# A change to a kernel

A Trainium2 kernel in Tile. Each change is traced through the code before it is run; then its result is given, and at the end why.

## The inputs

From the reference program:

~~~python
D_MODEL = 1024
BATCH = 1
SEQ = 1024
DEPTH = 2
DEC_BATCH = 8
DEC_SEQ = 16
PAST_LEN = 512
CHUNK = 64
A_WIDTH = 256
A_GROUPS = 4
A_GDIM = A_WIDTH // A_GROUPS
A_CHUNK = 128
B_HEADS = 4
B_DK = 64
B_DV = 64
B_KWIDTH = B_HEADS * B_DK
B_WIDTH = B_HEADS * B_DV
C_HEADS = 8
C_KV_HEADS = 2
C_REP = C_HEADS // C_KV_HEADS
C_HEAD_DIM = 64
C_WIDTH = C_HEADS * C_HEAD_DIM
C_KV_WIDTH = C_KV_HEADS * C_HEAD_DIM
WINDOW = 128
WIN_CHUNKS = WINDOW // CHUNK
CACHE_ROWS = min(WINDOW, PAST_LEN)
ROPE_DIM = C_HEAD_DIM // 4
ROPE_THETA = 500000.0
MIX_WIDTH = A_WIDTH + B_WIDTH + C_WIDTH
IN_SIZES = (A_WIDTH, A_WIDTH, A_WIDTH, B_KWIDTH, B_KWIDTH, B_WIDTH, B_WIDTH, C_WIDTH, C_KV_WIDTH, C_KV_WIDTH, C_WIDTH)
IN_WIDTH = sum(IN_SIZES)
DEEPNORM_ALPHA = (2 * DEPTH) ** 0.25
DEEPNORM_BETA = (8 * DEPTH) ** -0.25
LN_EPS = 1e-5
RMS_EPS = 1e-6
kernel_name = "hybrid_stream_gmlp_hgrn2_swa_step"
_drawn_inputs = setup_inputs
def setup_inputs(seed: int = 0) -> dict:
    key = jax.random.key(seed)
    ks = jax.random.split(key, 16)
    nrm = jax.random.normal
    f32 = jnp.float32
    return {
        "x_prompt": nrm(ks[0], (BATCH, SEQ, D_MODEL), f32),
        "x_sample": nrm(ks[1], (DEC_BATCH, DEC_SEQ, D_MODEL), f32),
        "cache_k": nrm(ks[2], (DEPTH, DEC_BATCH, CACHE_ROWS, C_KV_HEADS, C_HEAD_DIM), f32),
        "cache_v": nrm(ks[3], (DEPTH, DEC_BATCH, CACHE_ROWS, C_KV_HEADS, C_HEAD_DIM), f32),
        "state_hgrn": 0.5 * nrm(ks[4], (DEPTH, DEC_BATCH, B_HEADS, B_DK, B_DV), f32),
        "w_in": nrm(ks[5], (DEPTH, D_MODEL, IN_WIDTH), f32) * D_MODEL ** -0.5,
        "ln_v_g": 1.0 + 0.02 * nrm(ks[6], (DEPTH, A_WIDTH), f32),
        "ln_v_b": 0.02 * nrm(ks[7], (DEPTH, A_WIDTH), f32),
        "w_s": nrm(ks[8], (DEPTH, A_GROUPS, A_CHUNK, A_CHUNK), f32) * A_CHUNK ** -0.5,
        "b_s": 1.0 + 0.02 * nrm(ks[9], (DEPTH, A_GROUPS, A_CHUNK), f32),
        "lb_param": 0.1 * nrm(ks[10], (DEPTH, B_KWIDTH), f32),
        "norm_b_g": 1.0 + 0.02 * nrm(ks[11], (DEPTH, B_DV), f32),
        "sinks": 0.5 * nrm(ks[12], (DEPTH, C_HEADS), f32),
        "w_out": nrm(ks[13], (DEPTH, MIX_WIDTH, D_MODEL), f32) * (MIX_WIDTH ** -0.5) * DEEPNORM_BETA,
        "ln_g": 1.0 + 0.02 * nrm(ks[14], (DEPTH, D_MODEL), f32),
        "ln_b": 0.02 * nrm(ks[15], (DEPTH, D_MODEL), f32),
    }
def setup_inputs(seed=0):
    import zlib
    import numpy as np
    out = dict(_drawn_inputs(seed))
    spreads = {}
    factors = {'cache_k': 2.711,
     'state_hgrn': 2.893,
     'ln_v_g': 7.674,
     'ln_v_b': 7.883,
     'b_s': 27.216,
     'norm_b_g': 23.945,
     'sinks': 64.0}
    for name, (base, spread) in spreads.items():
        noise = np.random.default_rng([zlib.crc32(name.encode()), seed]).standard_normal(out[name].shape)
        drawn = base * np.exp(spread * noise) if base else spread * noise
        out[name] = __import__('jax').numpy.asarray(drawn.astype(out[name].dtype))
    for name, factor in factors.items():
        out[name] = (out[name] * factor).astype(out[name].dtype)
    return out
~~~

## The kernel

This version passes the check below.

~~~python
import numpy as np
from contextlib import ExitStack
import concourse.bass as bass
import concourse.tile as tile
from concourse import mybir
from concourse._compat import with_exitstack
F32 = mybir.dt.float32
F32R = mybir.dt.float32r
BF16 = mybir.dt.bfloat16
U32 = mybir.dt.uint32
AF = mybir.ActivationFunctionType
ALU = mybir.AluOpType
AX = mybir.AxisListType
PSUM = bass.MemoryType.PSUM
DRAM = bass.MemoryType.DRAM
DEPTH = 2
D = 1024
P = 128
CB = 256
ALPHA = float((2 * DEPTH) ** 0.25)
LN_EPS = 1e-5
RMS_EPS = 1e-6
TINY = float(2.0 ** -60)
NWST = 2
WDVE = (3,)
NB1 = 3
NC4 = 3
GROUPS = ((0, 1, 2), (3, 4, "s"), (5, 6, 7))
SG = 1
LEVELS = (32, 16, 8, 4)
_O = {}
_off = 0
for _n, _w in (("idn", 128), ("bo", 128), ("mAp", 128), ("mAs", 128), ("m4", 128), ("cos", 144), ("sin", 144),
               ("bo2", 2), ("par", 2), ("mh", 8), ("rmp", 128), ("rms", 128)):
    _O[_n] = (_off, _w)
    _off += _w
NCONST = _off
def _constants():
    c = np.zeros((128, NCONST), np.float32)
    def put(n, a):
        o, w = _O[n]
        c[:, o:o + w] = a
    j = np.arange(128)[:, None]
    i = np.arange(128)[None, :]
    put("idn", np.eye(128))
    put("bo", (j // 64 == i // 64))
    put("mAp", (j // 64 == i // 64) & (i // 8 > j // 8))
    put("mAs", (j // 16 == i // 16) & (i // 8 > j // 8))
    put("m4", (j // 8 == i // 8) & (i // 4 > j // 4))
    inv = np.power(500000.0, -np.arange(0, 16, 2) / 16.0).astype(np.float32)
    pos = np.concatenate([512 + np.tile(np.arange(16), 8), np.arange(1024)]).astype(np.float32)
    ang = (pos[:, None] * inv[None, :]).astype(np.float32).astype(np.float64)
    cos, sin = np.cos(ang), np.sin(ang)
    lay = lambda a: a.reshape(9, 128, 16).transpose(1, 0, 2).reshape(128, 144)
    put("cos", lay(np.concatenate([cos, cos], 1)))
    put("sin", lay(np.concatenate([-sin, sin], 1)))
    put("bo2", (j // 64 == np.arange(2)[None]) / 256.0)
    put("par", (j // 16 % 2 == np.arange(2)[None]))
    put("mh", -0.5)
    t = np.arange(128)
    put("rmp", (t % 64 != 0)[None])
    put("rms", (t % 16 != 0)[None])
    return c
@with_exitstack
def body(ctx: ExitStack, tc: tile.TileContext, A, O, cst):
    nc = tc.nc
    act, dve, pool, pe = nc.scalar, nc.vector, nc.gpsimd, nc.tensor
    kp = ctx.enter_context(tc.tile_pool(name="kp", bufs=1))
    sp = ctx.enter_context(tc.tile_pool(name="sp", bufs=1))
    ps_mm = ctx.enter_context(tc.tile_pool(name="ps_mm", bufs=2, space=PSUM))
    ps_ax = ctx.enter_context(tc.tile_pool(name="ps_ax", bufs=6, space=PSUM))
    dp = ctx.enter_context(tc.tile_pool(name="dp", bufs=1, space=DRAM))
    uid = [0]
    def T(tag, shape, bufs, dt=F32):
        uid[0] += 1
        return sp.tile(shape, dt, tag=tag, bufs=bufs, name=f"{tag}_{uid[0]}")
    def K(name, shape, dt=F32):
        return kp.tile(shape, dt, tag=name, name=name)
    def MM(shape):
        uid[0] += 1
        return ps_mm.tile(shape, F32, tag="mm", name=f"mm_{uid[0]}")
    def AXT(shape):
        uid[0] += 1
        return ps_ax.tile(shape, F32, tag="ax", name=f"ax_{uid[0]}")
    def copy(o, i):
        return act.activation(o, i, AF.Copy)
    rings = {}
    def acquire(tag, bufs, *writers):
        r = rings.setdefault(tag, [0, []])
        r[0] += 1
        k = r[0] - 1 - bufs
        if k >= 0:
            for w in writers:
                tc.add_manual_dep(w.ins, r[1][k].ins.name, mybir.DependencyInfo(
                    mybir.DependencyClass.NoSync, mybir.DependencyReason.SCHED_ONLY), reason="ring order")
    def release(tag, ins, n=1):
        rings[tag][1] += [ins] * n
    def tt(e, o, a, b, op):
        return e.tensor_tensor(o, a, b, op=op)
    def split(hi, lo, src, lo_eng):
        w = copy(hi, src)
        tt(lo_eng, lo, src, hi.bitcast(F32), ALU.subtract)
        return w
    ct = K("ct", [P, NCONST])
    nc.sync.dma_start(ct[:, 0:P], cst[:, 0:P])
    def C(n):
        o, w = _O[n]
        return ct[:, o:o + w]
    idn, bo, m4 = C("idn"), C("bo"), C("m4").bitcast(U32)
    bo2, par, mh = C("bo2"), C("par"), C("mh")
    cosT = C("cos").rearrange("p (t c) -> p t c", c=16)
    sinT = C("sin").rearrange("p (t c) -> p t c", c=16)
    mrow = K("mrow", [1, 320], BF16)
    dve.memset(mrow[:, 0:64], 1.0)
    dve.memset(mrow[:, 64:128], 0.0)
    dve.memset(mrow[:, 128:192], 1.0)
    dve.memset(mrow[:, 192:320], -1e30)
    m_lo, m_hi, m_neg = mrow[:, 0:128], mrow[:, 64:192], mrow[:, 192:320]
    sinkP = K("sinkP", [P, DEPTH, 8])
    nsinkP = K("nsinkP", [P, DEPTH, 8])
    sinkG = K("sinkG", [64, DEPTH, 2])
    sinkS = K("sinkS", [64, DEPTH, 2, 2])
    nsinkS = K("nsinkS", [64, DEPTH, 2, 2])
    lbt = K("lbt", [P, 2, DEPTH])
    lbm, lbe = K("lbm", [P, 2]), K("lbe", [P, 2, DEPTH])
    lbd, lb, lbo = K("lbd", [P, 2]), K("lb", [P, 2]), K("lbo", [P, 2])
    def params():
        nc.sync.dma_start(ct[:, P:], cst[:, P:])
        nc.sync.dma_start(sinkP.rearrange("p l h -> p (l h)"),
                          A["sinks"].rearrange("l h -> (l h)").partition_broadcast(P))
        dve.tensor_scalar(nsinkP, sinkP, -1.0, None, ALU.mult)
        for r in range(4):
            for l in range(DEPTH):
                nc.sync.dma_start(sinkG[r * 16:(r + 1) * 16, l, :].unsqueeze(2),
                                  A["sinks"][l].rearrange("(g r) -> g r", r=4)[:, r:r + 1].partition_broadcast(16))
        for b in range(2):
            dve.tensor_copy(sinkS[:, :, b, :], sinkG)
        dve.tensor_scalar(nsinkS, sinkS, -1.0, None, ALU.mult)
        for l in range(DEPTH):
            nc.sync.dma_start(lbt[:, :, l], A["lb_param"][l].rearrange("(q p) -> p q", p=P))
        tt(dve, lbm, lbt[:, :, 0], lbt[:, :, 1], ALU.max)
        tt(dve, lbe, lbt, lbm.unsqueeze(2).to_broadcast([P, 2, DEPTH]), ALU.subtract)
        act.activation(lbe, lbe, AF.Exp)
        tt(dve, lbd, lbe[:, :, 0], lbe[:, :, 1], ALU.add)
        dve.reciprocal(lbd, lbd)
        tt(dve, lb, lbe[:, :, 1], lbd, ALU.mult)
        dve.tensor_scalar(lbo, lb, -1.0, 1.0, ALU.mult, ALU.add)
    x1 = dp.tile([9 * P, D], F32, tag="x1", name="x1")
    def xrows(l, t):
        if l > 0:
            i = 0 if t == "s" else t + 1
            return x1[i * P:(i + 1) * P, :]
        return A["x_sample"].rearrange("b t d -> (b t) d") if t == "s" else A["x_prompt"][0, t * P:(t + 1) * P, :]
    def yrows(l, t):
        if l + 1 < DEPTH:
            i = 0 if t == "s" else t + 1
            return x1[i * P:(i + 1) * P, :]
        return O["y_sample"].rearrange("b t d -> (b t) d") if t == "s" else O["y_prompt"][0, t * P:(t + 1) * P, :]
    lay = {l: {} for l in range(DEPTH)}
    def setup_out(l):
        d = lay[l]
        for n, k in (("ln_g", "lng"), ("ln_b", "lnb")):
            d[k] = T(k, [P, D], 1)
            nc.sync.dma_start(d[k], A[n][l].partition_broadcast(P))
    def setup_b(l):
        d = lay[l]
        ng = T("ng", [P, 1], 2)
        for h in range(2):
            nc.sync.dma_start(ng[h * 64:(h + 1) * 64, :], A["norm_b_g"][l].unsqueeze(1))
        dve.tensor_scalar(ng, ng, 0.25, None, ALU.mult)
        S = T("S", [P, 2, 64], 2)
        acquire("S", 1, dve.memset(S, 0.0))
        d["ng"], d["S"] = ng, S
    def setup_a(l):
        d = lay[l]
        for n, k in (("ln_v_g", "vg"), ("ln_v_b", "vb")):
            d[k] = T(k, [P, 256], 1)
            nc.sync.dma_start(d[k], A[n][l].partition_broadcast(P))
        bsP, bsS = T("bsP", [P, 4], 2), T("bsS", [P, 4], 2)
        nc.sync.dma_start(bsP, A["b_s"][l].rearrange("g i -> i g"))
        for b in range(8):
            nc.sync.dma_start(bsS[b * 16:(b + 1) * 16, :], A["b_s"][l][:, 0:16].rearrange("g i -> i g"))
        d["bsP"], d["bsS"] = bsP, bsS
        d["raw"] = []
        raw = T("kvt", [P, 4, P], 1)
        acquire("kvt", 1, nc.sync.dma_start(raw, A["w_s"][l].rearrange("g i j -> i g j")))
        yield
        wsP, wsS = T("wsP", [P, 4, P], 1), T("wsS", [P, 4, P], 1)
        d["wsP"], d["wsS"] = wsP, wsS
        ps = AXT([P, 4, P])
        for g in range(4):
            tr = pe.transpose(ps[:, g, :], raw[:, g, :], idn)
        release("kvt", tr)
        copy(wsP, ps)
        dve.memset(wsP[64:128, :, 0:64], 0.0)
        raw = T("kvt", [P, 4, P], 1)
        acquire("kvt", 1, pool.memset(raw, 0.0))
        for b in range(8):
            s = slice(b * 16, (b + 1) * 16)
            nc.sync.dma_start(raw[s, :, s], A["w_s"][l][:, 0:16, 0:16].rearrange("g i j -> i g j"))
        yield
        ps = AXT([P, 4, P])
        for g in range(4):
            tr = pe.transpose(ps[:, g, :], raw[:, g, :], idn)
        release("kvt", tr)
        copy(wsS, ps)
    order = [(l, g) for l in range(DEPTH) for g in range(3)]
    IN_COLS = (2304, 1792, 2048, 1024, 768, 1280, 1536, 256, 2560, 2816, 0, 512)
    wlist = []
    for n, (l, g) in enumerate(order):
        for b, c in enumerate(IN_COLS):
            wlist.append((A["w_in"][l], c))
            if b == 2 and n > 0:
                wlist += [(A["w_out"][order[n - 1][0]], cb * CB) for cb in range(4)]
    wlist += [(A["w_out"][order[-1][0]], cb * CB) for cb in range(4)]
    wq = []
    wpos = [0]
    def issue_w():
        if wpos[0] >= len(wlist):
            return
        src, c0 = wlist[wpos[0]]
        wpos[0] += 1
        with tc.high_priority(offset=4000):
            wh, wl = T("wh", [P, 8, CB], 2, F32R), T("wl", [P, 8, CB], 2, F32R)
            for kk in range(4):
                st = T("wst", [P, 2, CB], NWST)
                nc.sync.dma_start(st, src[kk * 256:(kk + 1) * 256, c0:c0 + CB].rearrange("(k p) n -> p k n", p=P))
                split(wh[:, 2 * kk:2 * kk + 2, :], wl[:, 2 * kk:2 * kk + 2, :], st, dve if kk in WDVE else pool)
        wq.append((wh, wl))
    def next_w():
        w = wq.pop(0)
        issue_w()
        return w
    lanes = {"C": [], "B": [], "X": []}
    def step(name):
        lane = lanes[name]
        if lane:
            try:
                next(lane[0])
            except StopIteration:
                lane.pop(0)
                step(name) if name != "X" else None
    def drain(*names):
        while any(lanes[n] for n in names):
            for n in names:
                step(n)
    def tick():
        for n in ("C", "B", "X"):
            for _ in range(rate.get(n, 1)):
                step(n)
    rate = {}
    def prod(out, lh, ll, rh, rl):
        n = 0
        for a, b in ((lh, rh), (ll, rh), (lh, rl)):
            for k in range(8):
                pe.matmul(out, a(k), b(k), start=n == 0, stop=n == 23)
                n += 1
    def tok_major(w, x, tt_, evac):
        ps = MM([P, CB])
        prod(ps, lambda k: x[0][:, k, tt_ * P:(tt_ + 1) * P], lambda k: x[1][:, k, tt_ * P:(tt_ + 1) * P],
             lambda k: w[0][:, k, :], lambda k: w[1][:, k, :])
        evac(ps)
        tick()
    def feat_major(w, x, u, evac):
        ps = MM([P, 384])
        prod(ps, lambda k: w[0][:, k, u * P:(u + 1) * P], lambda k: w[1][:, k, u * P:(u + 1) * P],
             lambda k: x[0][:, k, :], lambda k: x[1][:, k, :])
        evac(ps)
        tick()
    def silu2(ps, n, out=None):
        t = T("tanh", [P, 384], 1)[:, 0:n]
        act.activation(t, ps, AF.Tanh, scale=0.5)
        out = t if out is None else out
        dve.scalar_tensor_tensor(out, t, 1.0, ps, ALU.add, ALU.mult)
        return out
    def rstd(out, var, eps):
        dve.tensor_scalar(out, var, eps, None, ALU.add)
        pool.tensor_tensor(out, out, mh[:, :out.shape[-1]], op=ALU.pow)
    kT = K("kT", [P, 4, 2, P], F32R)
    xh, xl = K("xh", [P, 8, 384], F32R), K("xl", [P, 8, 384], F32R)
    mixh, mixl = K("mixh", [P, 8, 384], F32R), K("mixl", [P, 8, 384], F32R)
    x, mix = (xh, xl), (mixh, mixl)
    def load_x(l, tiles):
        r = []
        for t in tiles:
            xr = T("xrow", [P, D], 3)
            nc.sync.dma_start(xr, xrows(l, t))
            r.append(xr)
        return r
    def build_x(xr, tl):
        for hf in range(2):
            ps = AXT([P, 4, P])
            for k in range(4):
                pe.transpose(ps[:, k, :], xr[:, (4 * hf + k) * P:(4 * hf + k + 1) * P], idn)
            o = (slice(None), slice(4 * hf, 4 * hf + 4), slice(tl * P, (tl + 1) * P))
            split(xh[o], xl[o], ps, dve)
    def rope(l, t, qk):
        ti = 0 if t == "s" else t + 1
        a, b = T("otmp", [P, 10, 16], 1), T("rot", [P, 10, 16], 1)
        cb = cosT[:, ti:ti + 1, :].to_broadcast([P, 10, 16])
        s0 = sinT[:, ti:ti + 1, 0:8].to_broadcast([P, 10, 8])
        s1 = sinT[:, ti:ti + 1, 8:16].to_broadcast([P, 10, 8])
        tt(dve, a, qk[:, :, 0:16], cb, ALU.mult)
        tt(dve, b[:, :, 0:8], qk[:, :, 8:16], s0, ALU.mult)
        tt(dve, b[:, :, 8:16], qk[:, :, 0:8], s1, ALU.mult)
        tt(dve, qk[:, :, 0:16], a, b, ALU.add)
        if t == "s":
            nc.sync.dma_start(O["new_k_sample"][l].rearrange("b t g d -> (b t) g d"), qk[:, 8:10, :])
        elif t == 7:
            nc.sync.dma_start(O["new_k_prompt"][l, 0], qk[:, 8:10, :])
    def qk_split(qk):
        qhl = T("c4", [P, 8, 2, 64], NC4, F32R)
        acquire("c4", NC4, split(qhl[:, :, 0, :], qhl[:, :, 1, :], qk[:, 0:8, :], dve))
        kd = T("kd", [P, 2, 2, 2, 64], 1, F32R)
        acquire("kd", 1, split(kd[:, :, 0], kd[:, :, 1], qk[:, 8:10, :].unsqueeze(2).to_broadcast([P, 2, 2, 64]), dve))
        return qhl, kd
    def k_transpose(kd):
        ps = AXT([P, 4, P])
        for c in range(4):
            tr = pe.transpose(ps[:, c, :], kd[:, c // 2, c % 2].rearrange("p a d -> p (a d)").bitcast(F32), idn)
        release("kd", tr)
        return ps
    def transposes(qhl, kd, slot, smp):
        copy(kT[:, :, slot, :], k_transpose(kd))
        qT = T("qT", [P, 8, P], 1, F32R)
        for hf in range(2):
            ps = AXT([P, 4, P])
            for h in range(4):
                tr = pe.transpose(ps[:, h, :], qhl[:, 4 * hf + h].rearrange("p a d -> p (a d)").bitcast(F32), idn)
            if smp:
                copy(qT.rearrange("p h t -> p (h t)").rearrange("p (b h i) -> p h b i", h=8, i=16)[:, 4 * hf:4 * hf + 4],
                     ps.rearrange("p h (b i) -> p h b i", i=16))
            else:
                copy(qT[:, 4 * hf:4 * hf + 4, :], ps)
        release("c4", tr)
        return qT
    def scores(l, t, g, qT):
        first, so = t == 0, t % 2
        sl = slice(so * P, (so + 1) * P) if first else slice(0, 256)
        m = T("sm", [P, 20], 12)
        mx, nM, rs, es, rc = (m[:, 4 * i:4 * i + 4] for i in range(5))
        pss = []
        for j in range(2):
            ps = AXT([P, 2, 256])
            pss.append(ps)
            for hh in range(2):
                for c in range(2):
                    kk = kT[:, 2 * g + c, so, :] if first else kT[:, 2 * g + c, :, :].rearrange("p s k -> p (s k)")
                    pe.matmul(ps[:, hh, sl], qT[:, 4 * g + 2 * j + hh, :], kk, start=hh + c == 0, stop=False)
            pe.matmul(ps[:, :, so * P + 64:so * P + 128], m_lo, m_neg, start=False, stop=first)
            if not first:
                pe.matmul(ps[:, :, (1 - so) * P:(1 - so) * P + 64], m_hi, m_neg, start=False, stop=True)
            dve.tensor_reduce(mx[:, 2 * j:2 * j + 2], ps[:, :, sl], AX.X, ALU.max)
        gs = slice(4 * g, 4 * g + 4)
        dve.scalar_tensor_tensor(nM, mx, -0.125, nsinkP[:, l, gs], ALU.mult, ALU.min)
        tt(dve, es, sinkP[:, l, gs], nM, ALU.add)
        pt = T("c4", [P, 4, 256], NC4)
        acquire("c4", NC4, *[act.activation(pt[:, h, sl], pss[h // 2][:, h % 2, sl], AF.Exp, bias=nM[:, h:h + 1],
                                            scale=0.125, accum_out=rs[:, h:h + 1]) for h in range(4)])
        act.activation(es, es, AF.Exp)
        tt(dve, es, es, rs, ALU.add)
        dve.reciprocal(rc, es)
        for h in range(4):
            dve.tensor_scalar(pt[:, h, sl], pt[:, h, sl], rc[:, h:h + 1], None, ALU.mult)
        return pt
    def p_transpose(pt, b, last):
        ps = AXT([P, 4, P])
        for h in range(4):
            tr = pe.transpose(ps[:, h, :], pt[:, h, b * P:(b + 1) * P], idn)
        ph, pl = T("php", [P, 4, P], 4, F32R), T("php", [P, 4, P], 4, F32R)
        acquire("php", 4, split(ph, pl, ps, dve))
        acquire("php", 4)
        if last:
            release("c4", tr)
        return ph, pl
    def attend(g, pso, vv, pp, first, last, oT):
        for n in range(2):
            mm = pe.matmul(pso.rearrange("p h t -> p (h t)"), vv[:, g].rearrange("p a d -> p (a d)"),
                           pp[n].rearrange("p h t -> p (h t)"), start=first and n == 0, stop=last and n == 1)
        release("php", mm, 2)
        if not last:
            return
        po = pso.rearrange("p (r two) t -> p r two t", two=2)
        tmp = T("otmp", [P, 2, P], 1)
        copy(tmp[0:64], po[64:128, :, 0, :])
        copy(tmp[64:128], po[0:64, :, 1, :])
        tt(dve, oT[0:64, 2 * g:2 * g + 2, :], po[0:64, :, 0, :], tmp[0:64], ALU.add)
        tt(dve, oT[64:128, 2 * g:2 * g + 2, :], po[64:128, :, 1, :], tmp[64:128], ALU.add)
    def lane_c(l, tiles, qks, vhl, vprev, vraw, oT):
        todo = [(tl, t) for tl, t in enumerate(tiles) if t != "s"]
        nt = len(todo)
        smp = nt < 3
        blocks = []
        for n, (tl, t) in enumerate(todo):
            for g in range(2):
                bs = [(1 - t % 2, vhl[tl - 1] if tl else vprev)] if t else []
                blocks.append((n, tl, t, g, bs + [(t % 2, vhl[tl])]))
        pre = qk_split(qks[todo[0][0]])
        yield
        qT = transposes(*pre, todo[0][1] % 2, False)
        yield
        pts, pps, pso = {}, {}, {}
        sgen = None
        for k in range(2 * len(blocks) + 4):
            u, ph = divmod(k, 2)
            if u >= 2 and u - 2 < len(blocks):
                n, tl, t, g, bs = blocks[u - 2]
                if ph == 0:
                    pso[u - 2] = AXT([P, 4, P])
                if ph < len(bs):
                    attend(g, pso[u - 2], bs[ph][1], pps.pop((u - 2, ph)), ph == 0, ph == len(bs) - 1,
                           oT[:, :, tl * P:(tl + 1) * P])
            if u >= 1 and u - 1 < len(blocks):
                bs = blocks[u - 1][4]
                if ph < len(bs):
                    pps[(u - 1, ph)] = p_transpose(pts[u - 1], bs[ph][0], ph == len(bs) - 1)
            if ph == 0 and u < len(blocks):
                n, tl, t, g, bs = blocks[u]
                pts[u] = scores(l, t, g, qT)
                if g == 0:
                    pre = qk_split(qks[todo[n + 1][0]]) if n + 1 < nt else (qk_split(qks[2]) if smp else None)
            if ph == 1 and u < len(blocks) and blocks[u][3] == 1:
                n = blocks[u][0]
                if n + 1 < nt:
                    qT = transposes(*pre, todo[n + 1][1] % 2, False)
                elif smp:
                    sgen = attn_sample(l, pre, oT[:, :, 2 * P:3 * P], vraw)
                    next(sgen)
            elif sgen is not None:
                next(sgen)
            yield
        if sgen is not None:
            yield from sgen
    def attn_sample(l, pre, oT, vown):
        qT = transposes(*pre, 1, True).rearrange("p h t -> p (h t)")
        ld = {}
        def load_k(bp):
            ckr = T("ckr", [P, 2, 2, 64], 1)
            nc.sync.dma_start(ckr.rearrange("p b g d -> p b (g d)"),
                              A["cache_k"][l, 2 * bp:2 * bp + 2].rearrange("b r g d -> r b (g d)"))
            return ckr
        def load_v(bp):
            cvr = T("cvr", [P, 4, 64], 1)
            nc.sync.dma_start(cvr.rearrange("p (b g) d -> p b (g d)", b=2),
                              A["cache_v"][l, 2 * bp:2 * bp + 2].rearrange("b r g d -> r b (g d)"))
            vnr = T("vnr", [16, 4, 64], 1)
            for b in range(2):
                r0 = (2 * bp + b) * 16
                nc.sync.dma_start(vnr[:, 2 * b:2 * b + 2, :].rearrange("p g d -> p (g d)"), vown[r0:r0 + 16, :])
            return cvr, vnr
        def k_split(ckr, b):
            kdc = T("kd", [P, 2, 2, 2, 64], 1, F32R)
            acquire("kd", 1, split(kdc[:, :, 0], kdc[:, :, 1], ckr[:, b].unsqueeze(2).to_broadcast([P, 2, 2, 64]), dve))
            return kdc
        ckr = load_k(0)
        yield
        psn = AXT([64, 8, 2, 16])
        for b in range(8):
            for g in range(2):
                for c in range(2):
                    pe.matmul(psn[:, b, g, :], qT[:, b * 128 + g * 64:b * 128 + g * 64 + 64],
                              kT[:, 2 * g + c, 1, b * 16:(b + 1) * 16], start=c == 0, stop=c == 1)
        sn = T("sn", [64, 16, 16], 1)
        copy(sn, psn.rearrange("p b g k -> p (b g) k"))
        mxn = T("mxn", [64, 16], 1)
        dve.tensor_reduce(mxn, sn, AX.X, ALU.max)
        kd = k_split(ckr, 0)
        yield
        kTc, pts, pcs, vs = {}, {}, {}, {}
        NB = 4
        for k in range(2 * NB + 6):
            u, ph = divmod(k, 2)
            if ph == 0 and 0 <= u - 3 < NB:
                bp = u - 3
                vc, vn, pc, pw = pcs.pop(bp)
                pso = AXT([P, 4, 64])
                for n in range(4):
                    vv = vc[:, n].rearrange("p a d -> p (a d)")
                    vw = vn[:, n].rearrange("p a d -> p (a d)")
                    for q, (a, b) in enumerate(((vv, pc[:, 0, n]), (vv, pc[:, 1, n]), (vw, pw[:, 0, n]),
                                                (vw, pw[:, 1, n]))):
                        mm = pe.matmul(pso[:, n, :], a, b, start=q == 0, stop=q == 3)
                release("php", mm, 4)
                po = pso.rearrange("p (b g) (r two t) -> p b (g r) two t", b=2, two=2, t=16)
                tmp = T("otmp", [P, 2, 4, 16], 1)
                for b in range(2):
                    bs = slice((2 * bp + b) * 16, (2 * bp + b + 1) * 16)
                    copy(tmp[0:64, b], po[64:128, b, :, 0, :])
                    copy(tmp[64:128, b], po[0:64, b, :, 1, :])
                    tt(dve, oT[0:64, :, bs], po[0:64, b, :, 0, :], tmp[0:64, b], ALU.add)
                    tt(dve, oT[64:128, :, bs], po[64:128, b, :, 1, :], tmp[64:128, b], ALU.add)
            if ph == 0 and 0 <= u - 2 < NB:
                bp = u - 2
                pt = pts.pop(bp)
                psc = AXT([P, 4, 64])
                for n in range(4):
                    pe.transpose(psc[:, n, :], pt[:, n, 0:128], idn[0:64, 0:64])
                psw = AXT([16, 4, 64])
                for n in range(4):
                    tr = pe.transpose(psw[:, n, :], pt[:, n, 128:144], idn[0:64, 0:64])
                release("c4", tr)
                cvr, vnr = vs.pop(bp)
                vc = T("php", [P, 4, 2, 64], 4, F32R)
                acquire("php", 4, split(vc[:, :, 0, :], vc[:, :, 1, :], cvr, dve))
                vn = T("php", [16, 4, 2, 64], 4, F32R)
                acquire("php", 4, split(vn[:, :, 0, :], vn[:, :, 1, :], vnr, dve))
                pc = T("php", [P, 2, 4, 64], 4, F32R)
                acquire("php", 4, split(pc[:, 0], pc[:, 1], psc, dve))
                pw = T("php", [16, 2, 4, 64], 4, F32R)
                acquire("php", 4, split(pw[:, 0], pw[:, 1], psw, dve))
                pcs[bp] = (vc, vn, pc, pw)
            if ph == 0 and 0 <= u - 1 < NB:
                bp = u - 1
                ps = AXT([64, 4, P])
                for b in range(2):
                    for g in range(2):
                        q0 = (2 * bp + b) * 128 + g * 64
                        for c in range(2):
                            mm = pe.matmul(ps[:, 2 * b + g, :], qT[:, q0:q0 + 64], kTc[bp][:, b, 2 * g + c, :],
                                           start=c == 0, stop=c == 1)
                release("c4", mm)
                m = T("sm", [64, 24], 12)
                mx, nM, rs, es, dn, rc = (m[:, 4 * i:4 * i + 4] for i in range(6))
                sk = sinkS[:, l].rearrange("p b g -> p (b g)")
                dve.tensor_reduce(mx, ps, AX.X, ALU.max)
                tt(dve, mx, mx, mxn[:, 4 * bp:4 * bp + 4], ALU.max)
                dve.scalar_tensor_tensor(nM, mx, -0.125, nsinkS[:, l].rearrange("p b g -> p (b g)"), ALU.mult, ALU.min)
                tt(dve, es, sk, nM, ALU.add)
                act.activation(es, es, AF.Exp)
                pt = T("c4", [64, 4, 144], NC4)
                nb = nM.unsqueeze(2)
                w0 = dve.scalar_tensor_tensor(pt[:, :, 0:128], ps, 0.125, nb.to_broadcast([64, 4, 128]), ALU.mult,
                                              ALU.add)
                w1 = dve.scalar_tensor_tensor(pt[:, :, 128:144], sn[:, 4 * bp:4 * bp + 4, :], 0.125,
                                              nb.to_broadcast([64, 4, 16]), ALU.mult, ALU.add)
                acquire("c4", NC4, w0, w1)
                act.activation(pt, pt, AF.Exp)
                dve.tensor_reduce(rs, pt, AX.X, ALU.add)
                tt(dve, dn, rs, es, ALU.add)
                dve.reciprocal(rc, dn)
                tt(dve, pt, pt, rc.unsqueeze(2).to_broadcast([64, 4, 144]), ALU.mult)
                pts[bp] = pt
                vs[bp] = load_v(bp)
            if u < NB:
                if ph == 0:
                    kTc[u] = T("c4", [P, 2, 4, P], NC4, F32R)
                wr = copy(kTc[u][:, ph], k_transpose(kd))
                if ph == 0:
                    acquire("c4", NC4, wr)
                    kd = k_split(ckr, 1)
                    if u + 1 < NB:
                        ckr = load_k(u + 1)
                elif u + 1 < NB:
                    kd = k_split(ckr, 0)
            yield
    def blk(a, s):
        return a.rearrange("p c (n s) -> p c n s", s=s)
    def dv(a, dl, base=0):
        o = {1: 256, 2: 448, 3: 576}[dl] - base
        return a[:, o:o + 64 * (4 - dl)].rearrange("p (c n s) -> p c n s", c=2, s=4 - dl)
    def hpre(t, tl, q2, kk, G):
        sl = slice(tl * P, (tl + 1) * P)
        smp = t == "s"
        levels = LEVELS[2:] if smp else LEVELS
        nl = len(levels)
        CH = 16 if smp else 64
        Gt, qt, kt = G[:, :, sl], q2[:, :, sl], kk[:, :, sl]
        X, F = T("X", [P, 4, 2, P], 1), T("F", [P, 640], 1)
        QG, D0 = (T(k, [P, 2, P], 1) for k in ("EG", "D0"))
        KD = F[:, 0:256].rearrange("p (c t) -> p c t", c=2)
        gl = blk(Gt, CH)[:, :, :, CH - 1:CH]
        tt(dve, F[:, 0:256].rearrange("p (c n s) -> p c n s", c=2, s=CH), gl.to_broadcast([P, 2, P // CH, CH]),
           blk(Gt, CH), ALU.subtract)
        g4, q4, k4 = blk(Gt, 4), blk(qt, 4), blk(kt, 4)
        for dl in (1, 2, 3):
            tt(dve, dv(F, dl), g4[:, :, :, dl:], g4[:, :, :, 0:4 - dl], ALU.subtract)
        act.activation(F, F, AF.Exp)
        act.activation(QG, Gt, AF.Exp)
        EG = T("egl", [P, 2, P // CH], 2)
        dve.tensor_copy(EG, blk(QG, CH)[:, :, :, CH - 1])
        xw = []
        for li, s in enumerate(levels):
            gv, xv = blk(Gt, 2 * s), blk(X[:, li], 2 * s)
            M = gv[:, :, :, s - 1:s].to_broadcast([P, 2, P // (2 * s), s])
            xw.append(tt(dve, xv[:, :, :, 0:s], M, gv[:, :, :, 0:s], ALU.subtract))
            xw.append(tt(dve, xv[:, :, :, s:], gv[:, :, :, s:], M, ALU.subtract))
        acquire("X", 1, *xw)
        act.activation(X[:, 0:nl], X[:, 0:nl], AF.Exp)
        tt(pool, KD, kt, KD, ALU.mult)
        for li, s in enumerate(levels):
            xv = blk(X[:, li], 2 * s)
            tt(pool, xv[:, :, :, 0:s], xv[:, :, :, 0:s], blk(kt, 2 * s)[:, :, :, 0:s], ALU.mult)
            tt(dve, xv[:, :, :, s:], xv[:, :, :, s:], blk(qt, 2 * s)[:, :, :, s:], ALU.mult)
        tt(pool, D0, qt, kt, ALU.mult)
        for dl in (1, 2, 3):
            tt(pool, dv(F, dl), dv(F, dl), k4[:, :, :, 0:4 - dl], ALU.mult)
            tt(dve, dv(F, dl), dv(F, dl), q4[:, :, :, dl:], ALU.mult)
        tt(pool, QG, qt, QG, ALU.mult)
        return X, F, D0, EG, QG, KD
    def lane_b(l, tiles, q2, kk, G, zb, vts):
        d = lay[l]
        hs = [(h, slice((h % 2) * 64, (h % 2) * 64 + 64), h // 2) for h in range(4)]
        pre = hpre(tiles[0], 0, q2, kk, G)
        fin = None
        yield
        for tl, t in enumerate(tiles):
            X, F, D0, EG, QG, KD = pre
            smp = t == "s"
            vt = vts[tl]
            sl = slice(tl * P, (tl + 1) * P)
            pst = AXT([P, 4, P])
            for c in range(2):
                pe.transpose(pst[:, c, :], KD[:, c, :], idn)
                pe.transpose(pst[:, 2 + c, :], vt[:, c * P:(c + 1) * P], idn)
            kvt = T("kvt", [P, 4, P], 1)
            acquire("kvt", 1, copy(kvt, pst))
            KDt, vT = kvt[:, 0:2, :].rearrange("p c t -> p (c t)"), kvt[:, 2:4, :]
            i8 = 0 if smp else 2
            psA = [AXT([P, 2, 2, P]) for _ in range(2)]
            def xx(h, li, s):
                return X[(h % 2) * 64:(h % 2) * 64 + 64, li, h // 2, s]
            for c in range(2):
                for lv in range(2):
                    for u in range(2):
                        f = xx(2 * c + u, i8 + lv, slice(0, P))
                        mm = pe.matmul(psA[u][:, c, lv, :], f, f, start=True, stop=True)
            if not smp:
                for h in range(4):
                    for a in range(4):
                        j, i = slice(32 * a, 32 * a + 16), slice(32 * a + 16, 32 * a + 32)
                        pe.matmul(psA[h % 2][j, h // 2, 0, i], xx(h, 1, j), xx(h, 1, i), start=True, stop=True)
                    for a in range(2):
                        j, i = slice(64 * a, 64 * a + 32), slice(64 * a + 32, 64 * a + 64)
                        mm = pe.matmul(psA[h % 2][j, h // 2, 0, i], xx(h, 0, j), xx(h, 0, i), start=True, stop=True)
            release("X", mm)
            AT = T("AT", [P, 4, P], 1)
            mA = C("mAs" if smp else "mAp")
            for u in range(2):
                au = AT.rearrange("p (c u) t -> p u c t", u=2)[:, u]
                tt(dve, au, psA[u][:, :, 0, :], mA.unsqueeze(1).to_broadcast([P, 2, P]), ALU.mult)
                dve.copy_predicated(au, m4.unsqueeze(1).to_broadcast([P, 2, P]), psA[u][:, :, 1, :])
            if fin is not None:
                fin()
            yield
            psd, pse = AXT([P, 2, P]), AXT([P, 384])
            pe.matmul(psd, bo, D0, start=True, stop=True)
            pe.matmul(pse, bo, F[:, 256:640], start=True, stop=True)
            dirc = T("t1b", [P, 2, P], NB1)
            v4, dd4 = blk(vT, 4), blk(dirc, 4)
            tt(dve, dirc, psd, vT, ALU.mult)
            for dl in (1, 2, 3):
                tt(dve, dv(F, dl), dv(pse, dl, 256), v4[:, :, :, 0:4 - dl], ALU.mult)
            for dl in (1, 2, 3):
                tt(pool, dd4[:, :, :, dl:4], dd4[:, :, :, dl:4], dv(F, dl), ALU.add)
            if smp:
                st = T("X", [P, 8, 2, 64], 1)
                sld = []
                for b in range(8):
                    ld = nc.sync.dma_start(st[:, b], A["state_hgrn"][l, b].rearrange("(c u) k v -> (u k) c v", u=2))
                    sld.append(ld)
                acquire("X", 1, *sld)
            yield
            pso = AXT([P, 2, P])
            for h, hp, c in hs:
                pe.matmul(pso[hp, c, :], vt[:, h * 64:(h + 1) * 64], AT[:, h, :], start=c == 0, stop=False)
            if smp:
                for b in range(8):
                    bs = slice(b * 16, (b + 1) * 16)
                    for h, hp, c in hs:
                        pe.matmul(pso[hp, c, bs], st[hp, b, c, :], QG[hp, c, bs], start=False, stop=b == 7 and c == 1)
                vm = F[:, 0:512].rearrange("p (u c) -> p u c", u=2)
                for u in range(2):
                    dve.tensor_scalar(vm[:, u, :], vt, par[:, u:u + 1], None, ALU.mult)
            else:
                psks = []
                for ch in range(2):
                    psk = AXT([P, 2, 64])
                    psks.append(psk)
                    rows = slice(64 * ch, 64 * ch + 64)
                    for h, hp, c in hs:
                        mk = pe.matmul(psk[hp, c, :], KDt[rows, h * 64:(h + 1) * 64], vt[rows, h * 64:(h + 1) * 64],
                                  start=True, stop=True)
                release("kvt", mk)
                def inter(ch):
                    cs = slice(64 * ch, 64 * ch + 64)
                    S = d["S"]
                    for h, hp, c in hs:
                        pe.matmul(pso[hp, c, cs], S[hp, c, :], QG[hp, c, cs], start=False, stop=ch == 1 and c == 1)
                    Sn = T("S", [P, 2, 64], 2)
                    for c in range(2):
                        up = dve.scalar_tensor_tensor(Sn[:, c, :], S[:, c, :], EG[:, c, ch:ch + 1],
                                                      psks[ch][:, c, :], ALU.mult, ALU.add)
                    if t == 7 and ch == 1:
                        release("S", up)
                    d["S"] = Sn
                inter(0)
            yield
            if smp:
                for q in range(4):
                    psk = AXT([P, 2, 2, 64])
                    for b2 in range(2):
                        b = 2 * q + b2
                        rows = slice(32 * q, 32 * q + 32)
                        for h, hp, c in hs:
                            mk = pe.matmul(psk[hp, b2, c, :], KDt[rows, h * 64:(h + 1) * 64],
                                           vm[rows, b2, h * 64:(h + 1) * 64], start=True, stop=True)
                    for b2 in range(2):
                        b = 2 * q + b2
                        for c in range(2):
                            up = dve.scalar_tensor_tensor(st[:, b, c, :], st[:, b, c, :], EG[:, c, b:b + 1],
                                                          psk[:, b2, c, :], ALU.mult, ALU.add)
                release("X", up)
                release("kvt", mk)
                for b in range(8):
                    nc.sync.dma_start(O["new_hgrn_sample"][l, b].rearrange("(c u) k v -> (u k) c v", u=2), st[:, b])
            else:
                inter(1)
                if t == 7:
                    nc.sync.dma_start(O["new_hgrn_prompt"][l, 0].rearrange("(c u) k v -> (u k) c v", u=2), d["S"])
            o = T("t1b", [P, 2, P], NB1)
            tt(dve, o, pso, dirc, ALU.add)
            sq = T("t1b", [P, 2, P], NB1)
            tt(dve, sq, o, o, ALU.mult)
            if tl < 2:
                pre = hpre(tiles[tl + 1], tl + 1, q2, kk, G)
            yield
            psm = AXT([P, 4])
            for c in range(2):
                pe.matmul(psm[:, 2 * c:2 * c + 2], sq[:, c, :], bo2, start=True, stop=True)
            r4 = T("sm", [P, 4], 12)
            rstd(r4, psm, RMS_EPS)
            rx = T("t1b", [P, 4, 64], NB1)
            dve.tensor_copy(rx, r4.unsqueeze(2).to_broadcast([P, 4, 64]))
            yield
            def fin(o=o, rx=rx, sl=sl):
                psr = AXT([P, 2, P])
                for c in range(2):
                    pe.transpose(psr[:, c, :], rx[:, 2 * c:2 * c + 2, :].rearrange("p h v -> p (h v)"), idn)
                tt(dve, o, psr, o, ALU.mult)
                dve.scalar_tensor_tensor(o, o, d["ng"][:, 0:1], zb[:, :, sl], ALU.mult, ALU.mult)
                split(mix[0][:, 2:4, sl], mix[1][:, 2:4, sl], o, pool)
        yield
        fin()
    def lane_a(l, g, v3, u3):
        d = lay[l]
        runs = [(0, 2, "P"), (2, 3, "S")] if g == SG else [(0, 3, "P")]
        for q in range(2):
            ps = AXT([P, 2, 3, 64])
            for a, b, m in runs:
                for e in range(2):
                    gg = 2 * q + e
                    pe.matmul(ps[:, e, a:b, :], d["ws" + m][:, gg, :], v3[:, a:b, gg * 64:(gg + 1) * 64],
                              start=True, stop=True)
            for a, b, m in runs:
                for e in range(2):
                    gg = 2 * q + e
                    cs = slice(gg * 64, (gg + 1) * 64)
                    dve.scalar_tensor_tensor(u3[:, a:b, cs], ps[:, e, a:b, :], d["bs" + m][:, gg:gg + 1], u3[:, a:b, cs],
                                             ALU.add, ALU.mult)
        yield
        yield
        for c in range(2):
            ps = AXT([P, 384])
            for tl in range(3):
                pe.transpose(ps[:, tl * P:(tl + 1) * P], u3[:, tl, c * P:(c + 1) * P], idn)
            split(mix[0][:, c, :], mix[1][:, c, :], ps, dve)
    def out_proj(l, tiles):
        d = lay[l]
        if "lng" not in d:
            setup_out(l)
        ys = load_x(l, tiles)
        sts = [T("lst", [P, 4, 6], 3) for _ in tiles]
        for cb in range(4):
            w = next_w()
            for tl, t in enumerate(tiles):
                cs = slice(cb * CB, (cb + 1) * CB)
                def ev(ps):
                    dve.scalar_tensor_tensor(ys[tl][:, cs], ys[tl][:, cs], ALPHA, ps, ALU.mult, ALU.add)
                    dve.bn_stats(sts[tl][:, cb, :], ys[tl][:, cs])
                    if cb == 3:
                        out_norm(l, t, ys[tl], sts[tl])
                tok_major(w, mix, tl, ev)
    def out_norm(l, t, y, st):
        d = lay[l]
        mv = T("sm", [P, 4], 12)
        dve.bn_aggr(mv[:, 0:2], st.rearrange("p a b -> p (a b)"))
        rstd(mv[:, 2:3], mv[:, 1:2], LN_EPS)
        dve.scalar_tensor_tensor(y, y, mv[:, 0:1], d["lng"], ALU.subtract, ALU.mult)
        dve.scalar_tensor_tensor(y, y, mv[:, 2:3], d["lnb"], ALU.mult, ALU.add)
        nc.sync.dma_start(yrows(l, t), y)
    ctx.enter_context(tc.manual_schedule(engines={mybir.EngineType.PE}))
    xrs = load_x(0, GROUPS[0])
    issue_w()
    params()
    pending = None
    vprev = None
    for tl in range(3):
        build_x(xrs[tl], tl)
    for n, (l, g) in enumerate(order):
        tiles = GROUPS[g]
        if g == 0:
            setup_b(l)
        d = lay[l]
        qks = [T("qk", [P, 10, 64], 3) for _ in tiles]
        vhl = [T("vhl", [P, 2, 2, 64], 4, F32R) if t != "s" else None for t in tiles]
        vraw = T("vraw", [P, 128], 1) if g > 0 else None
        w = next_w()
        for tl, t in enumerate(tiles):
            def ev(ps):
                dve.tensor_copy(qks[tl][:, 8:10, :], ps[:, 0:128].rearrange("p (g d) -> p g d", g=2))
                v = ps[:, 128:256].rearrange("p (g d) -> p g d", g=2)
                if t != "s":
                    split(vhl[tl][:, :, 0, :], vhl[tl][:, :, 1, :], v, dve)
                if t in ("s", 7):
                    copy(vraw, ps[:, 128:256])
                    dst = O["new_v_sample"][l].rearrange("b t g d -> (b t) (g d)") if t == "s" else \
                        O["new_v_prompt"][l, 0].rearrange("r g d -> r (g d)")
                    nc.sync.dma_start(dst, vraw)
            tok_major(w, x, tl, ev)
        for qb in range(2):
            w = next_w()
            for tl, t in enumerate(tiles):
                def ev(ps):
                    copy(qks[tl][:, 4 * qb:4 * qb + 4, :], ps.rearrange("p (h d) -> p h d", h=4))
                    if qb == 1:
                        rope(l, t, qks[tl])
                tok_major(w, x, tl, ev)
        drain("B", "X")
        oT = T("oT", [P, 4, 384], 1)
        lanes["C"].append(lane_c(l, tiles, qks, vhl, vprev, vraw, oT))
        vprev = vhl[2] if g != SG else vhl[1]
        if pending is not None:
            out_proj(*pending)
        if g == 0:
            lanes["X"].append(setup_a(l))
        fr, q2, kk, G, zb = (T("t3k", [P, 2, 384], 5) for _ in range(5))
        w = next_w()
        for u in range(2):
            feat_major(w, x, u, lambda ps: copy(fr[:, u, :], ps))
        act.activation(fr, fr, AF.Sigmoid)
        if l > 0:
            for u in range(2):
                dve.tensor_scalar(fr[:, u, :], fr[:, u, :], lbo[:, u:u + 1], lb[:, u:u + 1], ALU.mult, ALU.add)
        dve.tensor_scalar(kk, fr, -1.0, 1.0, ALU.mult, ALU.add)
        dve.tensor_scalar(fr, fr, 1.0, TINY, ALU.min, ALU.max)
        act.activation(fr, fr, AF.Ln)
        for u in range(2):
            for tl, t in enumerate(tiles):
                ts = slice(tl * P, (tl + 1) * P)
                dve.tensor_tensor_scan(G[:, u, ts], C("rms" if t == "s" else "rmp"), fr[:, u, ts], 0.0, ALU.mult, ALU.add)
        w = next_w()
        for u in range(2):
            feat_major(w, x, u, lambda ps: silu2(ps, 384, q2[:, u, :]))
        vts = [T("vt", [P, 256], 3) for _ in range(3)]
        w = next_w()
        for tl in range(3):
            tok_major(w, x, tl, lambda ps: copy(vts[tl], ps))
        lanes["B"].append(lane_b(l, tiles, q2, kk, G, zb, vts))
        w = next_w()
        for u in range(2):
            feat_major(w, x, u, lambda ps: silu2(ps, 384, zb[:, u, :]))
        v3 = T("t3k", [P, 3, 256], 5)
        w = next_w()
        mv = T("sm", [P, 3, 2], 12)
        for tl in range(3):
            def ev(ps):
                copy(v3[:, tl, :], ps)
                st = T("sm", [P, 6], 12)
                dve.bn_stats(st, v3[:, tl, :])
                dve.bn_aggr(mv[:, tl, :], st)
            tok_major(w, x, tl, ev)
        rs = T("sm", [P, 3], 12)
        rstd(rs, mv[:, :, 1], LN_EPS)
        for tl in range(3):
            dve.tensor_scalar(v3[:, tl, :], v3[:, tl, :], mv[:, tl, 0:1], rs[:, tl:tl + 1], ALU.subtract, ALU.mult)
        tt(pool, v3, v3, d["vg"].unsqueeze(1).to_broadcast([P, 3, 256]), ALU.mult)
        tt(pool, v3, v3, d["vb"].unsqueeze(1).to_broadcast([P, 3, 256]), ALU.add)
        if g == SG:
            nc.sync.dma_start(O["new_sgu_v_sample"][l].rearrange("b t c -> (b t) c"), v3[:, 2, :])
        drain("C")
        for cb in range(2):
            w = next_w()
            for u in range(2):
                c = 2 * cb + u
                def ev(ps):
                    z = silu2(ps, 384)
                    y = oT[:, c, :]
                    dve.scalar_tensor_tensor(y, y, 0.5, z, ALU.mult, ALU.mult)
                    split(mix[0][:, 4 + c, :], mix[1][:, 4 + c, :], y, pool)
                feat_major(w, x, u, ev)
        nxt = order[n + 1] if n + 1 < len(order) else None
        if nxt:
            xrs = load_x(nxt[0], GROUPS[nxt[1]])
        u3 = T("oT", [P, 3, 256], 1)
        w = next_w()
        for tl in range(3):
            tok_major(w, x, tl, lambda ps: copy(u3[:, tl, :], ps))
        drain("X")
        w = next_w()
        for tl in range(3):
            def ev(ps):
                z = silu2(ps, 256)
                dve.scalar_tensor_tensor(u3[:, tl, :], u3[:, tl, :], 0.5, z, ALU.mult, ALU.mult)
            tok_major(w, x, tl, ev)
            if nxt:
                build_x(xrs[tl], tl)
        lanes["X"].append(lane_a(l, g, v3, u3))
        pending = (l, tiles)
    drain("B", "X")
    out_proj(*pending)
_INS = ["x_prompt", "x_sample", "cache_k", "cache_v", "state_hgrn", "w_in", "ln_v_g", "ln_v_b", "w_s", "b_s",
        "lb_param", "norm_b_g", "sinks", "w_out", "ln_g", "ln_b"]
_OUTS = [("y_prompt", (1, 1024, 1024)), ("y_sample", (8, 16, 1024)), ("new_k_prompt", (2, 1, 128, 2, 64)),
         ("new_v_prompt", (2, 1, 128, 2, 64)), ("new_hgrn_prompt", (2, 1, 4, 64, 64)),
         ("new_k_sample", (2, 8, 16, 2, 64)), ("new_v_sample", (2, 8, 16, 2, 64)),
         ("new_hgrn_sample", (2, 8, 4, 64, 64)), ("new_sgu_v_sample", (2, 8, 16, 256))]
def kernel(**inputs):
    import concourse.bacc as bacc
    from concourse.bass_utils import run_bass_kernel_spmd
    nc = bacc.Bacc("TRN2", target_bir_lowering=False, num_devices=1)
    arrays, A, O = {}, {}, {}
    for n in _INS:
        a = np.ascontiguousarray(inputs[n])
        arrays[f"in_{n}"] = a
        A[n] = nc.dram_tensor(f"in_{n}", a.shape, mybir.dt.from_np(a.dtype), kind="ExternalInput").ap()
    arrays["in_const"] = _constants()
    cst = nc.dram_tensor("in_const", (128, NCONST), F32, kind="ExternalInput").ap()
    for n, s in _OUTS:
        O[n] = nc.dram_tensor(f"out_{n}", s, F32, kind="ExternalOutput").ap()
    with tile.TileContext(nc, schedule_with_timeline_sim=True) as tc:
        body(tc, A, O, cst)
    r = run_bass_kernel_spmd(nc, [arrays], core_ids=[0])
    return tuple(r.results[0][f"out_{n}"] for n, _ in _OUTS)
~~~

## The check

Each version is built for the chip and then run in the instruction-level simulator with its race detector on. The run must end, and the outputs must be finite and agree with the reference within bounds. A version can fail by a data race, a semaphore race, a deadlock, NaN or inf, wrong values, a read of memory that it has not written, or a refusal by the build. The simulator fills memory that was never written with NaN and refuses most reads of bytes that still belong to an earlier tile. Tile gives a tile its slot at its first write; tiles of one tag take their slots in the order in which the code first writes them, while other ready work may be reordered; a deadlock over slots is found when the kernel is built. The race detector takes semaphore waits and drains, with what follows from them, as order. Queue order serves between TensorE's matmuls and transposes, except in the row-tile case below; on another engine it does not order a compute instruction's write after an earlier compute instruction's read, whatever the distance. It also counts as data races, when nothing orders them, two engines on one PSUM bank and 32-partition quadrant, reads included; two matmuls from different row tiles of one tiling mode into one bank and quadrant; and two Pool instructions in which different Q7 cores both read or both write the same 16 partitions, the cores being counted from each operand's start partition. A wait on an engine's compute instruction covers its earlier compute instructions. Most reads of SBUF or PSUM bytes last written under another tensor's name are refused, padding included.

## Change 1, to the kernel above

~~~diff
--- before.py
+++ after.py
@@ -25,6 +25,10 @@
 WDVE = (3,)
 NB1 = 3
 NC4 = 3
+EVP = 0
+NMM = 2
+BST = 2
+NAX = 6
 GROUPS = ((0, 1, 2), (3, 4, "s"), (5, 6, 7))
 SG = 1
 LEVELS = (32, 16, 8, 4)
@@ -67,8 +71,8 @@
     act, dve, pool, pe = nc.scalar, nc.vector, nc.gpsimd, nc.tensor
     kp = ctx.enter_context(tc.tile_pool(name="kp", bufs=1))
     sp = ctx.enter_context(tc.tile_pool(name="sp", bufs=1))
-    ps_mm = ctx.enter_context(tc.tile_pool(name="ps_mm", bufs=2, space=PSUM))
-    ps_ax = ctx.enter_context(tc.tile_pool(name="ps_ax", bufs=6, space=PSUM))
+    ps_mm = ctx.enter_context(tc.tile_pool(name="ps_mm", bufs=NMM, space=PSUM))
+    ps_ax = ctx.enter_context(tc.tile_pool(name="ps_ax", bufs=NAX, space=PSUM))
     dp = ctx.enter_context(tc.tile_pool(name="dp", bufs=1, space=DRAM))
     uid = [0]
     def T(tag, shape, bufs, dt=F32):
@@ -185,6 +189,7 @@
         raw = T("kvt", [P, 4, P], 1)
         acquire("kvt", 1, nc.sync.dma_start(raw, A["w_s"][l].rearrange("g i j -> i g j")))
         yield
+        yield
         wsP, wsS = T("wsP", [P, 4, P], 1), T("wsS", [P, 4, P], 1)
         d["wsP"], d["wsS"] = wsP, wsS
         ps = AXT([P, 4, P])
@@ -198,7 +203,8 @@
         for b in range(8):
             s = slice(b * 16, (b + 1) * 16)
             nc.sync.dma_start(raw[s, :, s], A["w_s"][l][:, 0:16, 0:16].rearrange("g i j -> i g j"))
-        yield
+        for _ in range(3):
+            yield
         ps = AXT([P, 4, P])
         for g in range(4):
             tr = pe.transpose(ps[:, g, :], raw[:, g, :], idn)
@@ -210,7 +216,7 @@
     for n, (l, g) in enumerate(order):
         for b, c in enumerate(IN_COLS):
             wlist.append((A["w_in"][l], c))
-            if b == 2 and n > 0:
+            if b == 5 and n > 0:
                 wlist += [(A["w_out"][order[n - 1][0]], cb * CB) for cb in range(4)]
     wlist += [(A["w_out"][order[-1][0]], cb * CB) for cb in range(4)]
     wq = []
@@ -259,13 +265,15 @@
         ps = MM([P, CB])
         prod(ps, lambda k: x[0][:, k, tt_ * P:(tt_ + 1) * P], lambda k: x[1][:, k, tt_ * P:(tt_ + 1) * P],
              lambda k: w[0][:, k, :], lambda k: w[1][:, k, :])
-        evac(ps)
+        with tc.high_priority(offset=EVP):
+            evac(ps)
         tick()
     def feat_major(w, x, u, evac):
         ps = MM([P, 384])
         prod(ps, lambda k: w[0][:, k, u * P:(u + 1) * P], lambda k: w[1][:, k, u * P:(u + 1) * P],
              lambda k: x[0][:, k, :], lambda k: x[1][:, k, :])
-        evac(ps)
+        with tc.high_priority(offset=EVP):
+            evac(ps)
         tick()
     def silu2(ps, n, out=None):
         t = T("tanh", [P, 384], 1)[:, 0:n]
@@ -764,7 +772,7 @@
             for tl in range(3):
                 pe.transpose(ps[:, tl * P:(tl + 1) * P], u3[:, tl, c * P:(c + 1) * P], idn)
             split(mix[0][:, c, :], mix[1][:, c, :], ps, dve)
-    def out_proj(l, tiles):
+    def out_proj(l, tiles, bl=None):
         d = lay[l]
         if "lng" not in d:
             setup_out(l)
@@ -772,6 +780,8 @@
         sts = [T("lst", [P, 4, 6], 3) for _ in tiles]
         for cb in range(4):
             w = next_w()
+            if cb == BST and bl is not None:
+                lanes["B"].append(bl)
             for tl, t in enumerate(tiles):
                 cs = slice(cb * CB, (cb + 1) * CB)
                 def ev(ps):
@@ -829,8 +839,6 @@
         oT = T("oT", [P, 4, 384], 1)
         lanes["C"].append(lane_c(l, tiles, qks, vhl, vprev, vraw, oT))
         vprev = vhl[2] if g != SG else vhl[1]
-        if pending is not None:
-            out_proj(*pending)
         if g == 0:
             lanes["X"].append(setup_a(l))
         fr, q2, kk, G, zb = (T("t3k", [P, 2, 384], 5) for _ in range(5))
@@ -855,7 +863,11 @@
         w = next_w()
         for tl in range(3):
             tok_major(w, x, tl, lambda ps: copy(vts[tl], ps))
-        lanes["B"].append(lane_b(l, tiles, q2, kk, G, zb, vts))
+        bl = lane_b(l, tiles, q2, kk, G, zb, vts)
+        if pending is not None:
+            out_proj(*pending, bl)
+        else:
+            lanes["B"].append(bl)
         w = next_w()
         for u in range(2):
             feat_major(w, x, u, lambda ps: silu2(ps, 384, zb[:, u, :]))
@@ -877,7 +889,9 @@
         tt(pool, v3, v3, d["vb"].unsqueeze(1).to_broadcast([P, 3, 256]), ALU.add)
         if g == SG:
             nc.sync.dma_start(O["new_sgu_v_sample"][l].rearrange("b t c -> (b t) c"), v3[:, 2, :])
-        drain("C")
+        while lanes["C"]:
+            step("C")
+            step("B")
         for cb in range(2):
             w = next_w()
             for u in range(2):
~~~

### Trace

1. The diff, in order.
   - Constants `EVP=0`, `NMM=2`, `BST=2` and `NAX=6` are added. The two PSUM pools take `NMM` and `NAX`.
   - `setup_a` gets one more `yield` before the first transposes, and three instead of one before the second. Tags: `kvt`, `wsP`, `wsS`, `ax`.
   - `wlist` puts the four `w_out` blocks after index 5 instead of 2.
   - `evac(ps)` is wrapped in `tc.high_priority(offset=EVP)` in both product helpers.
   - `out_proj` takes `bl` and appends it to lane B at `cb == BST`.
   - The `out_proj` call moves from just after lane C is queued to after the `vts` products. Buffers: `mixh`/`mixl`, `xrow`, `lst`.
   - `drain("C")` becomes a loop that steps C and B in turn.

2. PSUM banks. The pools still hold 2 + 6 = 8 one-bank slots, and the Trainium skill gives 8 banks of 2 KiB per partition. The largest tile, `[P, 4, P]` fp32, is 2048 bytes. Nothing changes.

3. Does the weight order still match its use? `IN_COLS` indices 0, 1, 2 are kv, q, q. Index 3 (1024) feeds `fr`, 4 (768) feeds `q2` and 5 (1280) feeds `vts`. Then `out_proj` draws four blocks, and index 6 (1536) feeds `zb`. With `b == 5` the four `w_out` blocks lie exactly between `vts` and `zb`. The last group's `w_out` is appended after the loop, as before. The order matches.

4. `setup_a` and tag `kvt` (one slot). It is queued at `g == 0`, and the ticks that follow are 2 (`fr`), 2 (`q2`) and 3 (`vts`), 7 in all. Step 1 issues the first `raw` DMA and step 2 is empty. Step 3 transposes it, then memsets and loads the second `raw`. Steps 4 and 5 are empty, and step 6 transposes and ends the generator. So it is done by tick 6, before lane B exists and first writes its own `kvt`. At n = 3, `wsP` of layer 0 was last read in `lane_a`, which had ended before `drain("B", "X")` in that trip. `acquire`/`release` pairs therefore stay in order.

5. `mix` under the delayed `out_proj`. It must read the previous group's values before any write of the current group. The gate writes of `mix[..][:, 4 + c, :]` come after the C loop, and `lane_a`'s come at the next trip. Only `fin` of lane B could come early: `split(mix[0][:, 2:4, sl], ...)`. The question is which step calls it.

6. Steps of `lane_b`, counted by `yield`.
   - Step 1: `hpre` of tile 0.
   - Step 2: transposes, `psA`, `AT`; `fin` is None.
   - Step 3: `psd`, `pse`, `dirc`.
   - Step 4: `pso`, `inter(0)`.
   - Step 5: `inter(1)`, `o`, `sq`, next `hpre`.
   - Step 6: `psm`, `r4`, `rx`.
   - Step 7: `fin` is defined, tile 1's transposes and `AT` follow, then `fin()` runs for tile 0.

   In `out_proj`, lane B is appended at `cb == 2` before the tile loop. Three ticks follow at cb = 2 and three at cb = 3, with `rate` empty, so one step each. Lane B was empty after `drain("B", "X")`, so these are steps 1 to 6 exactly. `fin` at step 7 therefore falls after the last `out_proj` product, and `mix` is safe.

7. What else does `fin` read? The line is `dve.scalar_tensor_tensor(o, o, d["ng"][:, 0:1], zb[:, :, sl], ALU.mult, ALU.mult)`. It reads `zb[:, 0, 0:128]` and `zb[:, 1, 0:128]`. The only writer of `zb` is `silu2(ps, 384, zb[:, u, :])`, called from `feat_major(w, x, u, ...)` for u = 0, 1, after `out_proj` returns.

8. Run that for n = 1.
   - `out_proj` ends with lane B at step 6 done.
   - u = 0: the products are issued, `evac` writes `zb[:, 0, :]`, then `tick()` steps C and B. This B step is step 7, so `fin()` is issued here.
   - u = 1: the products are issued, and `evac` writes `zb[:, 1, :]` only now.

   So the read of `zb[:, 1, 0:128]` precedes its write in program order. Dependencies are recorded by order of access, so the later write waits on the read, never the other way.

9. What do those bytes hold? `zb` gets its slot at its first write, `zb[:, 0, :]`, so a slot exists. Tag `t3k` has 5 slots, and n = 0 used six tiles (`fr, q2, kk, G, zb, v3`), so by n = 1 every slot has had an earlier tile. Every earlier tile is 768 floats wide, so the second half, 384 floats per partition, was last written under another name. The check refuses that read. A scheduler cannot repair it, since the read-before-write edge is fixed.

10. Does n = 0 escape? There `pending` is None, so lane B is appended after `vts`. The two `zb` ticks are steps 1 and 2, and `fin` at step 7 comes after both halves are written. The before version also queued lane B just before `zb`. Only trips with a pending group fail, the first being n = 1.

11. Remaining places. The mixed C/B loop runs after `out_proj` and after `zb`, so its `fin` calls touch neither unread `mix` nor unwritten `zb`. In the moved call, `load_x` in `out_proj` takes `xrow` slots whose earlier users ended in `build_x`. `x1` rows for n = 3 come from n = 1's `out_proj`, before the load at n = 2. `EVP = 0` moves no reads or writes between tiles. No second fault appears.

12. Weighing. The early `fin` depends only on counted trips and not on timing, so it is met on every schedule: lane B has six steps in `out_proj`, and its seventh falls between the two `zb` writes. The forecast is a refused read of the second half of `zb` in the second group, bytes still under an earlier `t3k` tile's name.

Verdict before the run: it reads memory that it has not written, or goes out of bounds (chance of passing: 4 in 100).

### Result

The version read memory that it had not written, or went out of bounds.

~~~text
RuntimeError: Attempt to read data for sbuf tensor t3k_383_2589 (id: 281) accessed memory that's potentially conflicting with
  - t3k_166_1186 (line 80, id: 141)
~~~

## Trying a fix

Steps 7 to 9 already found this: `fin`, lane B's seventh step, reads second-half `zb` before its evacuation. The message's reader `t3k_383_2589` (id 281) fits that `zb`; `t3k_166_1186` (id 141) is the slot's earlier tile. `BST = 2` sets the count, so one block later suffices.

~~~diff
--- before.py
+++ after.py
@@ -28,5 +28,5 @@
 EVP = 0
 NMM = 2
-BST = 2
+BST = 3
 NAX = 6
 GROUPS = ((0, 1, 2), (3, 4, "s"), (5, 6, 7))
~~~

Lane B takes three steps in `out_proj` and steps 4 and 5 at the two `zb` ticks, so `fin` follows both writes. The third group still gets 3 + 2 + 3 + 4 + 6 = 18 steps before `setup_b(1)`, above the 15 that `release("S", up)` needs. Lanes C and B meet at new offsets over six `ax` slots, where a slot deadlock or a fault hidden by the early stop remains possible, though the held tiles fit. Chance of passing: 90 in 100.

The patched version passed the check.

The pass agrees with the step count, and the check found no second fault in the patched version, which was not run on a chip. The patch cures the fault by order. It gives up three of lane B's six steps beside `out_proj`; the moved call and the mixed C/B loop stay. Producing `zb` before `out_proj`, with `b == 6` in `wlist`, would be another place to mend, which no run tested.

## Why change 1 failed

The deciding rule is the check's: most reads of SBUF or PSUM bytes last written under another tensor's name are refused, this one among them. Before the change lane B was queued just before `zb`, so the two `zb` ticks were steps 1 and 2, and `fin` at step 7 came after both writes.

A chip would be harmed: the read is issued first in program order, so stale values would be multiplied into `mix` chunk 3, columns 0 to 127.

The trace in hindsight. The forecast and cause were right. Steps 6 to 8 decided it. Recounted, the six yields, the 3 + 3 ticks, the seven `setup_a` ticks and the width of 768 floats all hold.

Step 9's "by n = 1 every slot has had an earlier tile" was an inference. The message settles the point for the slot that matters by naming an earlier `t3k` tile.

The patched version's pass supports step 11, since the check found no other fault in what the patch keeps of the change.

To carry over. When a generator lane is started earlier by moving a call that ticks it, count its steps to the first one that reads a tile the main line still has to write, and check that every part of that tile which the step reads is written before it, trip by trip.
